# A change to a kernel

A Trainium2 kernel in Tile for eight cores. Each change is traced through the code before it is run; then its result is given, and at the end why.

## The inputs

From the reference program:

~~~python
D_MODEL = 1024
BATCH = 1
SEQ = 1024
DEPTH = 1
HEAD_DIM = 64
SWA_Q_HEADS = 8
SWA_KV_HEADS = 2
SWA_GROUP = SWA_Q_HEADS // SWA_KV_HEADS
WINDOW = 128
FOX_HEADS = 4
MLA_HEADS = 4
MLA_Q_RANK = 256
MLA_KV_RANK = 128
MLA_NOPE_DIM = 64
MLA_ROPE_DIM = 32
MLA_V_DIM = 64
ROPE_THETA = 10000.0
REL_BUCKETS = 32
REL_MAX_DIST = 128
D_FF = 2816
CONV_WIDTH = 3
Q_BLOCK = 128
EPS = 1e-6
NEG_INF = -1e30
SWA_WIDTH = SWA_Q_HEADS * HEAD_DIM
FOX_WIDTH = FOX_HEADS * HEAD_DIM
MLA_WIDTH = MLA_HEADS * MLA_V_DIM
MIX_WIDTH = SWA_WIDTH + FOX_WIDTH + MLA_WIDTH
SWA_COLS = (SWA_Q_HEADS + 2 * SWA_KV_HEADS) * HEAD_DIM
FOX_COLS = 3 * FOX_HEADS * HEAD_DIM + FOX_HEADS
MLA_COLS = MLA_Q_RANK + MLA_KV_RANK + MLA_ROPE_DIM
IN_COLS = SWA_COLS + FOX_COLS + MLA_COLS
MLA_QK_DIM = MLA_NOPE_DIM + MLA_ROPE_DIM
kernel_name = "hymba_swa_fox_mla_convffn_trunk"
_drawn_inputs = setup_float32
def setup_float32(seed: int = 0) -> dict:
    key = jax.random.key(0)
    ks = jax.random.split(key, 20)
    L, D = DEPTH, D_MODEL
    f32 = jnp.float32
    def nrm(k, shape, scale):
        return jax.random.normal(k, shape, f32) * scale
    def gain(k, shape):
        return 1.0 + 0.05 * jax.random.normal(k, shape, f32)
    return {
        "x": jax.random.normal(ks[0], (BATCH, SEQ, D), f32),
        "attn_pre_norm": gain(ks[1], (L, D)),
        "w_in": nrm(ks[2], (L, D, IN_COLS), D ** -0.5),
        "forget_bias": 2.0 + 0.5 * jax.random.normal(ks[3], (L, FOX_HEADS), f32),
        "swa_sinks": nrm(ks[4], (L, SWA_Q_HEADS), 0.5),
        "rel_bias": nrm(ks[5], (REL_BUCKETS, SWA_Q_HEADS), 0.5),
        "q_latent_norm": gain(ks[6], (L, MLA_Q_RANK)),
        "w_uq": nrm(ks[7], (L, MLA_Q_RANK, MLA_HEADS * MLA_QK_DIM), MLA_Q_RANK ** -0.5),
        "kv_latent_norm": gain(ks[8], (L, MLA_KV_RANK)),
        "w_ukv": nrm(ks[9], (L, MLA_KV_RANK, MLA_HEADS * (MLA_NOPE_DIM + MLA_V_DIM)), MLA_KV_RANK ** -0.5),
        "group_norm": gain(ks[10], (L, MIX_WIDTH)),
        "w_out": nrm(ks[11], (L, MIX_WIDTH, D), MIX_WIDTH ** -0.5),
        "attn_post_norm": gain(ks[12], (L, D)),
        "ffn_pre_norm": gain(ks[13], (L, D)),
        "w_up": nrm(ks[14], (L, D, 2 * D_FF), D ** -0.5),
        "conv_w": nrm(ks[15], (L, CONV_WIDTH, 2 * D_FF), CONV_WIDTH ** -0.5),
        "conv_b": nrm(ks[16], (L, 2 * D_FF), 0.02),
        "w_down": nrm(ks[17], (L, D_FF, D), D_FF ** -0.5),
        "ffn_post_norm": gain(ks[18], (L, D)),
    }
def setup_float32(seed=0):
    import zlib
    import numpy as np
    out = dict(_drawn_inputs(seed))
    spreads = {}
    factors = {'swa_sinks': 8.0, 'q_latent_norm': 2.715, 'conv_b': 3.423}
    for name, (base, spread) in spreads.items():
        noise = np.random.default_rng([zlib.crc32(name.encode()), seed]).standard_normal(out[name].shape)
        drawn = base * np.exp(spread * noise) if base else spread * noise
        out[name] = __import__('jax').numpy.asarray(drawn.astype(out[name].dtype))
    for name, factor in factors.items():
        out[name] = (out[name] * factor).astype(out[name].dtype)
    return out
def setup_inputs():
    return {k: jnp.asarray(v).astype(jnp.bfloat16) for k, v in setup_float32(0).items()}
~~~

## The kernel

This version passes the check below. Parts that the changes do not touch are left out, as marked.

~~~python
import math
import ml_dtypes
import numpy as np
import concourse.bass as bass
from concourse import mybir
from concourse.libnrt import (
    PhysicalAddress,
    get_dma_mask_from_physical,
    logical_to_physical_core_id,
)
from concourse.replica_groups import get_cc_xor_peer_info
AF = mybir.ActivationFunctionType
ALU = mybir.AluOpType
AX = mybir.AxisListType
BF = mybir.dt.bfloat16
F32 = mybir.dt.float32
EPS = 1e-6
NEG = -1e30
RG = [list(range(8))]
HALF = 1408
NT = 11
def input_shard_spec():
    every = ("core_a", "core_b", "hbm")
    return {"rel_bias": (None, every), "swa_sinks": (None, every)}
def _bucket(d):
    me = 16
    dd = max(d, 0)
    if dd < me:
        return dd
    lr = np.log(np.float32(dd) / np.float32(me)) / np.float32(math.log(128 / me))
    return min(me + int(np.float32(lr) * np.float32(16)), 31)
def _consts():
# ... lines 33 to 46 left out
    for u in range(384):
        for base, d in ((0, 255 - u), (384, u - 127)):
            if 0 <= d < 128:
                oh[_bucket(d), base + u] = 1.0
            else:
                oh[32, base + u] = NEG
    pos = np.arange(1024, dtype=np.float32)
# ... lines 54 to 60 left out
    return c.reshape(128, -1).astype(bf), oh.astype(bf), tab
def _narrow(mask, n):
    out = 0
    while mask and out.bit_count() < n:
        low = mask & -mask
        out |= low
        mask &= ~low
    return out
def kernel(tc, ins, outs):
# ... lines 70 to 76 left out
    V, S, P, T = nc.vector, nc.scalar, nc.gpsimd, nc.tensor
    SYNC = mybir.DependencyInfo(mybir.DependencyClass.Sync, mybir.DependencyReason.DATA)
    with (
        tc.tile_pool(name="sb", bufs=1) as sb,
        tc.tile_pool(name="wk", bufs=2) as wk,
        tc.tile_pool(name="pp", bufs=8, space=bass.MemoryType.PSUM) as pp,
        tc.tile_pool(name="dr", bufs=1, space=bass.MemoryType.DRAM) as dr,
    ):
        def ps(shape, dt=F32):
            return pp.tile(shape, dt, tag="bank", name="bank")
        def mm(o, l, r, start, stop):
            return T.matmul(o, l, r, start=start, stop=stop)
        def pace(dma, on):
            tc.add_manual_dep(dma.ins, on.ins.name, SYNC, reason="pace")
        def rstd(o, i, tmp, scale=1.0):
            S.activation(tmp, i, AF.Ln, bias=EPB[:], scale=scale)
            S.activation(o, tmp, AF.Exp, scale=-0.5)
        def rows(name):
            return ins[name][0].rearrange("(a p) -> a p", p=128)
        def warm(n):
            d = ps([128, 512])
            for _ in range(n):
                mm(d[:], WZ[:, 0:128], WZ[:], True, True)
        pid = nc.partition_id()
        par = pid % 2
        XR = sb.tile([128, 1024], BF, name="XR", tag="xr")
        nc.sync.dma_start(out=XR[:], in_=ins["x"][0, bass.ds(pid * 128, 128), :])
        CB = sb.tile([128, 7, 128], BF, name="CB")
        cbv = cb_d[:, :].rearrange("p (a b) -> p a b", a=7)
        IDN = CB[:, 0, :]
        G0 = sb.tile([8, 128], BF, name="G0")
        G1 = sb.tile([3, 128], BF, name="G1")
        REL = sb.tile([33, 1], BF, name="REL")
        WZ = sb.tile([128, 512], BF, name="WZ")
        V.memset(WZ[:], 0.0)
        V.memset(REL[32:33], 1.0)
        EPB = sb.tile([128, 1], F32, name="EPB")
        V.memset(EPB[:], EPS)
        G = sb.tile([128, 128], BF, name="G")
        V.memset(G[:], 0.0)
        S.dma_start(out=CB[:, 0:1], in_=cbv[:, 0:1])
        nc.sync.dma_start(out=G0[0:8], in_=rows("attn_pre_norm"))
        OH = sb.tile([33, 768], BF, name="OH")
        S.dma_start(out=OH[:], in_=oh_d[:, :])
# ... lines 121 to 123 left out
        WAF = sb.tile([128, 8, 1536], BF, name="WAF", tag="wbig")
        WA, WF = WAF[:, :, 0:768], WAF[:, :, 768:1536]
        WM = sb.tile([128, 8, 416], BF, name="WM")
# ... lines 127 to 129 left out
        WL = sb.tile([128, 8, 4], BF, name="WL")
        FBB = sb.tile([128, 4], BF, name="FBB")
        SKB = sb.tile([128, 1], BF, name="SKB")
# ... lines 133 to 139 left out
        S1 = sb.tile([128, 8, F1], BF, name="S1", tag="s1")
        R1 = sb.tile([128, 8, F1], BF, name="R1")
        S2 = sb.tile([128, 8, F2], BF, name="S2", tag="s2")
        R2 = sb.tile([128, 8, F2], BF, name="R2")
        OM = sb.tile([128, 2, 8, 66], BF, name="OM")
        MX = sb.tile([128, 2, 8, 66], BF, name="MX")
        H2 = sb.tile([128, 2, 2, 8, 66], BF, name="H2")
        YR = sb.tile([128, 2, 512], BF, name="YR")
        OUT = sb.tile([128, 2, 512], BF, name="OUT")
        GB = dr.tile([8, 64, 1024], BF, name="GB")
        GS = (R1[:, :, 0:256], R2[:, :, 0:256])
# ... lines 151 to 156 left out
        KC = sb.tile([128, 4, 128], BF, name="KC")
        for a, v in enumerate((1 / 1024, 1 / 256, 1 / 128, 1.0)):
            P.memset(KC[:, a], v)
        WKR = sb.tile([128, 8, 96], BF, name="WKR", tag="wkr")
        P.memset(WKR[:], 0.0)
        WQR = sb.tile([128, 2, 4, 96], BF, name="WQR")
        P.memset(WQR[:], 0.0)
        nc.sync.dma_start(out=WM[:], in_=wv[:, :, 1540:1956])
        ROPE = sb.tile([96, 4, 128], F32, name="ROPE", tag="yg")
        nc.sync.dma_start(out=ROPE[64:96], in_=tab_d[:, :, bass.ds(pid * 128, 128)])
        WUQ = sb.tile([128, 2, 384], BF, name="WUQ")
        WUK = sb.tile([128, 4, 128], BF, name="WUK")
# ... lines 169 to 174 left out
        with tc.collective(
            replica_groups=RG,
            shared_outs=[R1[:], R2[:], MX[:], H2[:, 1], YR[:], GB[:],],
            sems=13,
        ) as cc:
            man.__enter__()
            SQ = sb.tile([128, 1024], BF, name="SQ", tag="q2")
            ssq = sb.tile([128, 1], F32, name="ssq")
            rst = sb.tile([128, 1], F32, name="rst")
            XS = sb.tile([128, 1024], BF, name="XS", tag="xs")
            S.activation(SQ[:], XR[:], AF.Square, accum_out=ssq[:])
            rstd(rst[:], ssq[:], ssq[:], 1 / 1024)
            GT0 = sb.tile([128, 8], F32, name="GT0")
# ... lines 188 to 190 left out
            GT = sb.tile([128, 128], F32, name="GT")
            def gain(a, n, w):
                return GT[:, a : a + n].unsqueeze(2).to_broadcast([128, n, w])
            warm(2)
            for hh in range(2):
                V.tensor_scalar(XS[:, hh * 512 : (hh + 1) * 512], XR[:, hh * 512 : (hh + 1) * 512], rst[:], None, ALU.mult)
            HT = sb.tile([128, 8, 128], BF, name="HT")
            pxa = ps([128, 5, 128], BF)
# ... lines 199 to 204 left out
            for k in range(5, 8):
                S.activation(HT[:, k], pxb[:, k - 5], AF.Copy, scale=GT0[:, k : k + 1])
            RB = sb.tile([33, 128], BF, name="RB")
            V.tensor_copy(RB[:], REL[:].to_broadcast([33, 128]))
            VB = sb.tile([128, 768], BF, name="VB")
            pqs = []
            for b in range(2):
# ... lines 212 to 217 left out
                if b == 0:
                    for hh in range(2):
                        pb = ps([128, 384])
                        mm(pb[:], RB[:], OH[:, hh * 384 : (hh + 1) * 384], True, True)
                        V.tensor_copy(VB[:, hh * 384 : (hh + 1) * 384], pb[:])
                    VD = dr.tile([128, 768], BF, name="VD")
                    nc.sync.dma_start(out=VD[:], in_=VB[:])
                    BQ = sb.tile([128, 256], BF, name="BQ")
                    BT = sb.tile([128, 256], BF, name="BT")
# ... lines 227 to 235 left out
            z = sb.tile([128, 4], F32, name="z")
            az = sb.tile([128, 4], F32, name="az")
            ez = sb.tile([128, 4], F32, name="ez")
            lz = sb.tile([128, 4], F32, name="lz")
            lf = sb.tile([128, 4], F32, name="lf")
            s1e = S1[0:64].rearrange("p (a b) f -> p a b f", b=2)
            S.activation(s1e[:, 0:2, 0, 0:128], pqs[0][0:64], AF.Copy, scale=0.125)
            S.activation(s1e[:, 0:2, 1, 0:128], pqs[0][64:128], AF.Copy, scale=0.125)
            V.tensor_scalar(s1e[:, 2:4, 0, 0:128], pqs[1][0:64], 0.125, None, ALU.mult)
            V.tensor_scalar(s1e[:, 2:4, 1, 0:128], pqs[1][64:128], 0.125, None, ALU.mult)
            S.activation(S1[0:64, 0:4, 128:256], pk[0:64].unsqueeze(1).to_broadcast([64, 4, 128]), AF.Copy)
            V.tensor_tensor(z[:], pL[:], FBB[:], ALU.add)
            S.activation(az[:], z[:], AF.Abs)
            S.activation(ez[:], az[:], AF.Exp, scale=-1.0)
            S.activation(lz[:], ez[:], AF.Ln, bias=1.0)
            S.activation(S1[0:64, 4:8, 128:256], pk[64:128].unsqueeze(1).to_broadcast([64, 4, 128]), AF.Copy)
            V.tensor_copy(S1[:, 0:4, 256:320], pw[:, 0:64].unsqueeze(1).to_broadcast([128, 4, 64]))
            V.scalar_tensor_tensor(lf[:], z[:], 0.0, lz[:], ALU.min, ALU.subtract)
            V.tensor_copy(S1[:, 0:4, 320], lf[:])
            V.tensor_tensor(S1[:, 0:4, 321], lf[:], S1[:, 0:4, 320], ALU.subtract)
            last1 = V.tensor_copy(S1[:, 4:8, 256:320], pw[:, 64:128].unsqueeze(1).to_broadcast([128, 4, 64]))
            i1 = cc.remote_dma_broadcast_einops(R1[:], S1[:], remote_sem=cc.sems[0], rearrange="R P S F -> S P R F")
            trig1 = cc.last_trigger
            pace(nc.sync.dma_start(out=BQ[:], in_=bass.AP(VD[:].tensor, 127, [[767, 128], [1, 256]])), last1)
            pace(nc.sync.dma_start(out=BT[:], in_=bass.AP(VD[:].tensor, 384 + 127, [[767, 128], [1, 256]])), last1)
# ... lines 261 to 263 left out
            XC = sb.tile([128, 1024], BF, name="XC", tag="xr")
            XH = sb.tile([4, 1024], BF, name="XH", tag="xh")
            for q in range(2):
                pace(nc.sync.dma_start(out=XC[64 * q : 64 * q + 64], in_=ins["x"][0, bass.ds(pid * 64 + 512 * q, 64), :]), last1)
                first = pid * 64 + 510 if q else (pid * 64 + 1022) % 1024
                nc.sync.dma_start(out=XH[2 * q : 2 * q + 2], in_=ins["x"][0, bass.ds(first, 2), :])
            for a, nm in ((8, "attn_post_norm"), (16, "ffn_pre_norm")):
# ... lines 271 to 285 left out
            FLG = sb.tile([128, 1], F32, name="FLG")
# ... lines 287 to 294 left out
            GT1 = sb.tile([128, 3], F32, name="GT1")
# ... lines 296 to 302 left out
            LSQ = sb.tile([128, 3, 128], BF, name="LSQ")
# ... lines 304 to 314 left out
            RS = sb.tile([128, 2, 128], F32, name="RS", tag="rs")
            rstd(RS[:], pst[:], RS[:])
            cc.wait_inc(cc.sems[0], i1, acquire=[R1[:]])
            VA1 = sb.tile([128, 8, 128], BF, name="VA1")
            VA2 = sb.tile([128, 8, 128], BF, name="VA2")
            T1 = sb.tile([128, 8, 128], BF, name="T1", tag="q2")
            T2 = sb.tile([128, 8, 128], BF, name="T2")
            TK = sb.tile([128, 8, 128], BF, name="TK", tag="tk")
            one8 = sb.tile([128, 8], F32, name="one8")
# ... lines 324 to 333 left out
            SKF = sb.tile([128, 1], F32, name="SKF")
            V.tensor_copy(SKF[:], SKB[:])
            sc8 = sb.tile([128, 8], F32, name="sc8")
            f8 = sb.tile([128, 4, 8], F32, name="f8")
            m1 = sb.tile([128, 8], F32, name="m1")
            m2 = sb.tile([128, 8, 2], F32, name="m2")
            P1 = sb.tile([128, 8, 256], BF, name="P1", tag="p1t")
            PO, PTs, PA = {}, {}, {}
            def p1_(g):
                PA[g] = ps([128, 2, 256])
                for a in range(2):
                    i = 2 * g + a
                    b0 = 128 if i == 0 else 0
                    mm(PA[g][:, a, b0:256], R1[:, i, 0:128], R1[:, max(i - 1, 0) : i + 1, 128:256], True, True)
            def ttr(i):
                b0 = 128 if i == 0 else 0
                jk = wk.tile([128, 256], BF, name="jk", tag="jk")
                V.tensor_tensor_reduce(
                    jk[:, b0:256], PA[i // 2][:, i % 2, b0:256], BQ[:, b0:256], 1.0, SKF[:], ALU.add, ALU.max, m1[:, i : i + 1]
                )
            def p2_(g):
                p2 = ps([128, 2, 256])
                for a in range(2):
                    j = 2 * g + a
                    n = 256 if j < 7 else 128
                    mm(p2[:, a, 0:n], R1[:, j, 128:256], R1[:, j : j + n // 128, 0:128], True, False)
                    mm(p2[:, a, 0:n], IDN, BT[:, 0:n], False, True)
                if g < 3:
                    S.activation(P1[:, 2 * g : 2 * g + 2], p2[:], AF.Exp)
                else:
                    S.activation(P1[:, 6], p2[:, 0], AF.Exp)
                    S.activation(P1[:, 7, 0:128], p2[:, 1, 0:128], AF.Exp)
            RC = {}
            def pvs(g):
                po = ps([128, 4, 128])
                mm(po[:], CB[:, 2], R1[:, 4 * g : 4 * g + 4, 0:128], True, False)
                for a in range(4):
                    i = 4 * g + a
                    if i > 0:
                        mm(po[:, a], VA1[:, i - 1], P1[:, i - 1, 128:256], False, False)
                    mm(po[:, a], VA1[:, i], P1[:, i, 0:128], False, a == 3)
                RC["s", g] = po
            def rts(g):
                po = RC["s", g]
                rc = wk.tile([64, 4, 128], F32, name="rc", tag="rc")
                S.activation(rc[:], po[0:64], AF.Ln)
                S.activation(rc[:], rc[:], AF.Exp, scale=-1.0)
                RC["s", g] = (po, rc)
            def muls(g):
                po, rc = RC["s", g]
                V.tensor_tensor(
                    OM[64:128, g, :, 2:66],
                    po[64:128].rearrange("p a (b c) -> p (a b) c", b=2),
                    rc[:].rearrange("p a (b c) -> p (a b) c", b=2),
                    ALU.mult,
                )
            def c1(i):
                n = i + 1
                PA["c", i] = []
                for c in range(0, n, 4):
                    w = min(4, n - c)
                    pa = ps([128, 4, 128])
                    last = c + w == n
                    mm(pa[:, 0:w], R2[:, i, 0:128], R2[:, c : c + w, 128:256], True, not last)
                    if last:
                        mm(pa[:, w - 1], IDN, CB[:, 3], False, True)
                    PA["c", i].append((pa, w))
            def red(i, part=(0, 1)):
                ch = PA["c", i]
                if len(ch) == 1:
                    pa, w = ch[0]
                    V.tensor_reduce(T2[:, i, 99:100], pa[:, 0:w], AX.XY, ALU.max, negate=True)
                    return
                for q in part:
                    pa, w = ch[q]
                    V.tensor_reduce(m2[:, i, q : q + 1], pa[:, 0:w], AX.XY, ALU.max)
                if 1 in part:
                    P.tensor_scalar(T2[:, i, 99:100], m2[:, i, 0:1], m2[:, i, 1:2], -1.0, ALU.max, ALU.mult)
            def c1p():
                pa = ps([128, 4, 128])
                mm(pa[:, 0:2], R2[:, 1, 0:128], R2[:, 0:2, 128:256], True, False)
                mm(pa[:, 1], IDN, CB[:, 3], False, True)
                mm(pa[:, 2], R2[:, 0, 0:128], R2[:, 0, 128:256], True, False)
                mm(pa[:, 2], IDN, CB[:, 3], False, True)
                PA["c", 1] = pa
            def redp():
                pa = PA["c", 1]
                V.tensor_reduce(T2[:, 1, 99:100], pa[:, 0:2], AX.XY, ALU.max, negate=True)
                V.tensor_reduce(T2[:, 0, 99:100], pa[:, 2], AX.X, ALU.max, negate=True)
            PTR = {}
            def tTp():
                pt = ps([128, 2, 128], BF)
                for i in range(2):
                    T.transpose(pt[:, i], T2[:, i], IDN)
                PTR["p"] = pt
            def tCp():
                V.tensor_copy(R2[96:128, 0:2, 0:128], PTR["p"][96:128])
            def c2p():
                PT = wk.tile([128, 8, 128], BF, name="PT", tag="PT", bufs=3)
                pa = ps([128, 4, 128])
                for n, (j, i) in enumerate(((0, 1), (1, 1), (0, 0))):
                    mm(pa[:, n], R2[:, j, 128:256], R2[:, i, 0:128], True, j < i)
                    if j == i:
                        mm(pa[:, n], IDN, CB[:, 4], False, True)
                S.activation(PT[:, 0:3], pa[:, 0:3], AF.Exp)
                PTs[1] = PT
                PTs[0] = PT[:, 2:8]
            def tT(i):
                pt = ps([128, 128], BF)
                T.transpose(pt[:], T2[:, i], IDN)
                PTR[i] = pt
            def tC(i):
                V.tensor_copy(R2[96:128, i, 0:128], PTR[i][96:128])
            def c2(i):
                n = i + 1
                PTs[i] = wk.tile([128, 8, 128], BF, name="PT", tag="PT", bufs=3)
                for c in range(0, n, 4):
                    w = min(4, n - c)
                    pa = ps([128, 4, 128])
                    for j in range(c, c + w):
                        mm(pa[:, j - c], R2[:, j, 128:256], R2[:, i, 0:128], True, j < i)
                        if j == i:
                            mm(pa[:, j - c], IDN, CB[:, 4], False, True)
                    S.activation(PTs[i][:, c : c + w], pa[:, 0:w], AF.Exp)
            def pv_(i):
                g = i // 2
                if i % 2 == 1:
                    PO[g] = ps([128, 2, 128])
                for j in range(i + 1):
                    mm(PO[g][:, i % 2], VA2[:, j], PTs[i][:, j], j == 0, j == i)
                if i % 2 == 0:
                    rc = wk.tile([64, 2, 128], F32, name="rc2", tag="rc")
                    S.activation(rc[:], PO[g][64:128], AF.Ln)
                    S.activation(rc[:], rc[:], AF.Exp, scale=-1.0)
                    RC["c", g] = rc
            def mulc(g):
                V.tensor_tensor(
                    OM[0:64, g // 2, 4 * (g % 2) : 4 * (g % 2) + 4, 2:66],
                    PO[g][0:64].rearrange("p a (b c) -> p (a b) c", b=2),
                    RC["c", g][:].rearrange("p a (b c) -> p (a b) c", b=2),
                    ALU.mult,
                )
            RT = sb.tile([96, 2, 4, 128], F32, name="RT", tag="f4")
            RK = sb.tile([96, 3, 128], F32, name="RK")
# ... lines 478 to 480 left out
            LN = sb.tile([128, 3, 128], BF, name="LN")
# ... lines 482 to 487 left out
            mm(pF[:, 1], KC[:, 3], R1[:, :, 321], False, True)
            V.tensor_tensor_scan(sc8[:], one8[:], pF[:, 1], 0.0, ALU.mult, ALU.add)
            ttr(0)
            V.tensor_tensor(f8[:, 0], pF[:, 1], sc8[:], ALU.subtract)
# ... lines 492 to 511 left out
            mm(pvv[:], LN[:, 2], WUK[:, :, 64:128], True, True)
            S.activation(S2[0:64, 4:8, 0:128], pu[0:64], AF.Copy, scale=96 ** -0.5)
            S.activation(S2[0:64, 4:8, 128:256], pkn[0:64], AF.Copy)
            S.activation(S2[:, 4:8, 256:320], pvv[:], AF.Copy)
            s2e = S2[0:64, 0:4].rearrange("p (a b) f -> p a b f", b=2)
            V.tensor_tensor(RT[64:96, 0], pu[64:96], ROPE[64:96, 0:1].to_broadcast([32, 4, 128]), ALU.mult)
            V.tensor_tensor(RT[64:96, 1], pv[64:96], ROPE[64:96, 1:2].to_broadcast([32, 4, 128]), ALU.mult)
            P.tensor_tensor(
                S2[64:96, 4:8, 128:256],
                RK[64:96, 0:1].to_broadcast([32, 4, 128]),
                RK[64:96, 1:2].to_broadcast([32, 4, 128]),
                ALU.add,
            )
            P.tensor_tensor(S2[64:96, 4:8, 0:128], RT[64:96, 0], RT[64:96, 1], ALU.add)
            pfs = []
            for b in range(2):
# ... lines 528 to 533 left out
                p1_(2 + b)
            S.activation(s2e[:, :, 0, 0:128], pfs[0][0:64], AF.Copy, scale=0.125)
            S.activation(s2e[:, :, 1, 0:128], pfs[0][64:128], AF.Copy, scale=0.125)
            S.activation(s2e[:, :, 0, 128:256], pfs[1][0:64], AF.Copy)
            S.activation(s2e[:, :, 1, 128:256], pfs[1][64:128], AF.Copy)
            pfv = ps([128, 256])
            for k in range(8):
                mm(pfv[:], HT[:, k], WF[:, k, 512:768], k == 0, k == 7)
            last2 = S.activation(S2[:, 0:4, 256:320], pfv[:].rearrange("p (h d) -> p h d", h=4), AF.Copy)
            for i in range(4, 8):
                ttr(i)
            V.tensor_scalar(T1[:, :, 64], m1[:], -1.0, None, ALU.mult)
            S.activation(T1[:, :, 65], T1[:, :, 64], AF.Exp, bias=SKF[:])
            i2 = cc.remote_dma_broadcast_einops(R2[:], S2[:], remote_sem=cc.sems[1], rearrange="R P S F -> S P R F")
            trig2 = cc.last_trigger
            cc.wait_inc(cc.sems[1], i2, acquire=[R2[:]])
            WO = sb.tile([128, 8, 1024], BF, name="WO")
            wov = ins["w_out"][0].rearrange("(a c p) d -> a p c d", a=2, p=64)
            pace(nc.sync.dma_start(out=WO[0:64], in_=wov[1]), last2)
            pace(nc.sync.dma_start(out=WO[64:128], in_=wov[0]), last2)
            WU = sb.tile([128, 2, 8, HALF], BF, name="WU")
            wuvv = ins["w_up"][0].rearrange("(k p) c -> p k c", p=128)
            def load_up(a, b, on):
                for gu in range(2):
                    pace(
                        nc.sync.dma_start(
                            out=WU[:, gu, :, a * 128 : b * 128],
                            in_=wuvv[:, :, bass.ds(par * HALF + gu * 2816 + a * 128, (b - a) * 128)],
                        ),
                        on,
                    )
            XT = sb.tile([128, 2, 8, 66], BF, name="XT")
            pms = []
            for a in range(2):
                pm = ps([128, 4, 128], BF)
                pms.append(pm)
                for i in range(4):
                    T.transpose(pm[:, i], T1[:, 4 * a + i], IDN)
            S.activation(R1[64:96, 0:4, 0:128], pms[0][64:96], AF.Copy)
            V.tensor_copy(R1[64:96, 4:8, 0:128], pms[1][64:96])
            pkts = []
# ... lines 575 to 584 left out
            WD = sb.tile([128, NT, 1024], BF, name="WD", tag="wbig")
            wdv = ins["w_down"][0]
            def load_down(a, b, on):
                pace(
                    nc.sync.dma_start(
                        out=WD[:, a:b],
                        in_=wdv[bass.ds(par * HALF + a * 128, (b - a) * 128), :].rearrange("(t p) d -> p t d", p=128),
                    ),
                    on,
                )
            nh = sb.tile([128, 1], F32, name="nh")
            P.memset(nh[:], -0.5)
            GP2 = sb.tile([128, 512], BF, name="GP2")
            FOLD = sb.tile([128, 128], F32, name="FOLD")
            X1R = sb.tile([128, 2, 4, 128], BF, name="X1R", tag="xs")
            hops = {}
            def share(q):
                if q:
                    V.tensor_copy(OM[:, 1, 0, 0:2], OM[:, 0, 7, 64:66])
                hops["o", q] = V.tensor_copy(OM[:, q, 1:8, 0:2], OM[:, q, 0:7, 64:66])
                sem = cc.sems[2 + 9 * q]
                i3 = cc.remote_dma_broadcast_einops(MX[:, q], OM[:, q], remote_sem=sem, rearrange="R P S F -> S P R F")
                hops["i", q] = (sem, i3)
            def chain(q):
                st = {}
                def root(o, i, shape):
                    RL = sb.tile([128] + shape, F32, name="RL", tag="rs")
                    rstd(o, i, RL[:])
                def s0():
                    sem, i3 = hops["i", q]
                    cc.wait_inc(sem, i3, acquire=[MX[:, q]])
                    MQ = sb.tile([128, 8, 66], BF, name="MQ", tag="m2t")
                    V.tensor_tensor(MQ[:, 0:4], MX[:, q, 0:4], MX[:, q, 0:4], ALU.mult)
                    S.activation(MQ[:, 4:8], MX[:, q, 4:8], AF.Square)
                    MG = sb.tile([128, 8, 66], BF, name="MG", tag="tk")
                    V.tensor_tensor(MG[:, 0:4], MX[:, q, 0:4], gain(24, 4, 66), ALU.mult)
                    P.tensor_tensor(MG[:, 4:8], MX[:, q, 4:8], gain(28, 4, 66), ALU.mult)
                    st["MQ"], st["MG"] = MQ, MG
                def s1():
                    pn = ps([128, 2, 66])
                    for hh in range(2):
                        for c in range(8):
                            mm(pn[:, hh], CB[:, 5 if c // 4 == hh else 6], st["MQ"][:, c], c == 0, c == 7)
                    RN = sb.tile([128, 2, 66], BF, name="RN", tag="wkr")
                    root(RN[:], pn[:], [2, 66])
                    MN = sb.tile([128, 8, 66], BF, name="MN", tag="mn")
                    for hh in range(2):
                        V.tensor_tensor(
                            MN[:, 4 * hh : 4 * hh + 4],
                            st["MG"][:, 4 * hh : 4 * hh + 4],
                            RN[:, hh : hh + 1].to_broadcast([128, 4, 66]),
                            ALU.mult,
                        )
                    st["MN"] = MN
                def s2(halves=(0, 4)):
                    if halves[0] == 0:
                        st["ZQ"] = sb.tile([128, 8, 66], BF, name="ZQ", tag="z2t")
                        st["ZG"] = sb.tile([128, 8, 66], BF, name="ZG", tag="zg")
                    ZQ, ZG = st["ZQ"], st["ZG"]
                    for d0 in halves:
                        pz = ps([128, 4, 66])
                        for d in range(4):
                            for c in range(8):
                                mm(pz[:, d], WO[:, c, (d0 + d) * 128 : (d0 + d + 1) * 128], st["MN"][:, c], c == 0, c == 7)
                        S.activation(ZQ[:, d0 : d0 + 4], pz[:], AF.Square)
                        V.tensor_tensor(ZG[:, d0 : d0 + 4], pz[:], gain(8 + d0, 4, 66), ALU.mult)
                def s3():
                    pz2 = ps([128, 66])
                    RZ = sb.tile([128, 1, 66], BF, name="RZ", tag="rz")
                    for d in range(8):
                        mm(pz2[:], KC[:, 0], st["ZQ"][:, d], d == 0, d == 7)
                    root(RZ[:, 0], pz2[:], [66])
                    ZG = st["ZG"]
                    X1 = sb.tile([128, 8, 66], BF, name="X1", tag="x1")
                    XQ = sb.tile([128, 8, 66], BF, name="XQ", tag="m2t")
                    XG = sb.tile([128, 8, 66], BF, name="XG", tag="z2t")
                    for hh in range(2):
                        r = slice(4 * hh, 4 * hh + 4)
                        V.tensor_tensor(ZG[:, r], ZG[:, r], RZ[:].to_broadcast([128, 4, 66]), ALU.mult)
                    for hh in range(2):
                        r = slice(4 * hh, 4 * hh + 4)
                        V.tensor_tensor(X1[:, r], ZG[:, r], XT[:, q, r], ALU.add)
                        if hh == 0:
                            S.activation(XQ[:, r], X1[:, r], AF.Square)
                        else:
                            V.tensor_tensor(XQ[:, r], X1[:, r], X1[:, r], ALU.mult)
                    if q == 0:
                        P.tensor_tensor(XG[:, 0:4], X1[:, 0:4], gain(16, 4, 66), ALU.mult)
                        V.tensor_tensor(XG[:, 4:8], X1[:, 4:8], gain(20, 4, 66), ALU.mult)
                    else:
                        P.tensor_tensor(XG[:], X1[:], gain(16, 8, 66), ALU.mult)
                    st["X1"], st["XQ"], st["XG"] = X1, XQ, XG
                def s4():
                    px2 = ps([128, 66])
                    RX = sb.tile([128, 1, 66], BF, name="RX", tag="rx")
                    for d in range(8):
                        mm(px2[:], KC[:, 0], st["XQ"][:, d], d == 0, d == 7)
                    root(RX[:, 0], px2[:], [66])
                    if q == 0:
                        V.tensor_scalar(RX[:, 0, 0:2], RX[:, 0, 0:2], FLG[:], None, ALU.mult)
                    hops["h", q] = V.tensor_tensor(H2[:, 0, q], st["XG"][:], RX[:].to_broadcast([128, 8, 66]), ALU.mult)
                def s5():
                    for arm in tc.SwitchCoreId([mybir.EngineType.Pool], n=128):
                        p = get_cc_xor_peer_info(arm.logical, 1, node_id_4=arm.node_id_4)
                        cc.remote_dma(
                            H2[:, 1, q], H2[:, 0, q], remote_sem=cc.sems[3 + q],
                            pid=p.peer_pid, routing_id=p.peer_routing_id, dma_engine_mask=p.peer_dma_mask,
                        )
                    cc.wait_inc(cc.sems[3 + q], 16, acquire=[H2[:, 1, q]])
                def s6():
                    p1r = ps([64, 8, 128], BF)
                    for k in range(8):
                        T.transpose(p1r[:, k], st["X1"][:, k, 2:66], IDN)
                    S.activation(X1R[0:64, q], p1r[:, 0:4], AF.Copy)
                    S.activation(X1R[64:128, q], p1r[:, 4:8], AF.Copy)
                return [s0, s1, s2, s3, s4, s5, s6]
            A0 = chain(0)
            c1(3)
            c1(2)
            p2_(3)
            red(3)
            c1p()
            red(2)
            pvs(0)
            rts(0)
            tT(3)
            tC(3)
            redp()
            c2(3)
            S.activation(R2[96:128, 4:8, 128:256], pkts[1][96:128], AF.Copy)
            tT(2)
            tC(2)
            c2(2)
            tTp()
            tCp()
            muls(0)
            c2p()
            c1(7)
            red(7, (0,))
            pv_(3)
            pv_(2)
            red(7, (1,))
            mulc(1)
            pv_(1)
            pv_(0)
            c1(6)
            red(6, (0,))
            mulc(0)
            share(0)
            for a, b in ((0, 2), (2, 4), (4, 6)):
                load_up(a, b, hops["o", 0])
            red(6, (1,))
            tT(7)
            tC(7)
            pg = ps([128, 128], BF)
            T.transpose(pg[:], G[:], IDN)
            V.tensor_copy(GT[:], pg[:])
            pxc = ps([128, 8, 128], BF)
            for k in range(8):
                T.transpose(pxc[:, k], XC[:, k * 128 : (k + 1) * 128], IDN)
            pxh = ps([128, 8, 4], BF)
            for k in range(8):
                T.transpose(pxh[:, k], XH[:, k * 128 : (k + 1) * 128], IDN[0:4, 0:4])
            for q in range(2):
                S.activation(XT[:, q, :, 2:66], pxc[:, :, 64 * q : 64 * q + 64], AF.Copy)
            for q in range(2):
                V.tensor_copy(XT[:, q, :, 0:2], pxh[:, :, 2 * q : 2 * q + 2])
            c1(5)
            red(5)
            c2(7)
            pvs(1)
            tT(6)
            tC(6)
            A0[0]()
            c1(4)
            red(4)
            A0[1]()
            c2(6)
            rts(1)
            tT(5)
            tC(5)
            tT(4)
            tC(4)
            muls(1)
            A0[2]()
            A0[3]()
            c2(5)
            pv_(7)
            A0[4]()
            A0[5]()
            pv_(6)
            c2(4)
            mulc(3)
            pv_(5)
            pv_(4)
            mulc(2)
            share(1)
            load_up(6, 8, hops["h", 0])
            load_up(8, 11, hops["o", 1])
            load_down(0, 4, hops["o", 1])
            load_down(4, 8, hops["o", 1])
            load_down(8, 11, hops["o", 1])
            for c in range(2):
                pace(
                    nc.sync.dma_start(
                        out=GP2[64 * c : 64 * c + 64],
                        in_=ins["ffn_post_norm"][0:1, c * 512 : c * 512 + 512].to_broadcast([64, 512]),
                    ),
                    hops["o", 1],
                )
                P.tensor_tensor(FOLD[:, 64 * c : 64 * c + 64], CB[:, 0, 0:64], CB[:, 0, 64:128], ALU.add)
            warm(2)
            man.__exit__(None, None, None)
            rest = chain(1)
            AT = sb.tile([128, NT, 2, 128], BF, name="AT", tag="s1")
            YP = sb.tile([128, 2, 1024], BF, name="YP", tag="s2")
            PY = {}
            CV = {}
            def upm(q, t, gu):
                pu2 = ps([128, 2, 66])
                for k in range(8):
                    mm(pu2[:], WU[:, gu, k, t * 128 : (t + 1) * 128], H2[:, :, q, k], k == 0, k == 7)
                t1 = wk.tile([128, 2, 64], F32, name="cv", tag=f"cv{gu}", bufs=3)
                w0 = 35 + gu * 33 + t
                cb = 101 + gu * 11 + t
                S.activation(t1[:], pu2[:, :, 2:66], AF.Identity, bias=GT[:, cb : cb + 1], scale=GT[:, w0 + 22 : w0 + 23])
                CV[q, t, gu] = (pu2, t1, w0)
            def tap1(q, t, gu):
                pu2, t1, w0 = CV[q, t, gu]
                V.scalar_tensor_tensor(t1[:], pu2[:, :, 1:65], GT[:, w0 + 11 : w0 + 12], t1[:], ALU.mult, ALU.add)
            def tap0(q, t, gu):
                pu2, t1, w0 = CV[q, t, gu]
                t2 = wk.tile([128, 2, 64], BF, name="cw", tag=f"cw{gu}", bufs=10)
                V.scalar_tensor_tensor(t2[:], pu2[:, :, 0:64], GT[:, w0 : w0 + 1], t1[:], ALU.mult, ALU.add)
                CV[q, t, gu] = t2
            def gelu(q, t):
                gl = wk.tile([128, 128], BF, name="gl", tag="gl", bufs=4)
                S.activation(gl[:], CV[q, t, 0][:].rearrange("p a b -> p (a b)"), AF.Gelu_apprx_tanh)
                CV[q, t, 2] = gl
            def glu(q, t):
                gl = CV[q, t, 2]
                (P if q == 0 and t % 2 and t < 9 else V).tensor_tensor(AT[:, t, q], gl[:], CV[q, t, 1][:].rearrange("p a b -> p (a b)"), ALU.mult)
            def down(q, hh, ts):
                if ts[0] == 0:
                    PY[q, hh] = ps([128, 512])
                for t in ts:
                    mm(PY[q, hh][:], AT[:, t, q], WD[:, t, hh * 512 : (hh + 1) * 512], t == 0, t == NT - 1)
                if ts[-1] == NT - 1:
                    send(q, hh)
            YO = sb.tile([128, 2, 512], BF, name="YO", tag="x1o")
            def send(q, hh):
                cs = slice(hh * 512, (hh + 1) * 512)
                if q and hh == 0:
                    hops["y"] = V.tensor_copy(YP[64:128, q, cs], PY[q, hh][64:128])
                else:
                    S.activation(YP[64:128, q, cs], PY[q, hh][64:128], AF.Copy)
                if hh == 0:
                    return
                sem = cc.sems[5 + q]
                for arm in tc.SwitchCoreId([mybir.EngineType.Pool], n=128):
                    p = get_cc_xor_peer_info(arm.logical, 1, node_id_4=arm.node_id_4)
                    for h in range(2):
                        cc.remote_dma(
                            YR[h * 64 : h * 64 + 64, q], YP[64:128, q, h * 512 : h * 512 + 512], remote_sem=sem,
                            pid=p.peer_pid, routing_id=p.peer_routing_id, dma_engine_mask=p.peer_dma_mask,
                        )
                cc.wait_inc(sem, 32, acquire=[YR[:, q]])
                if q:
                    V.tensor_copy(YO[0:64, q], PY[q, 0][0:64])
                else:
                    S.activation(YO[0:64, q], PY[q, 0][0:64], AF.Copy)
                S.activation(YO[64:128, q], PY[q, 1][0:64], AF.Copy)
            FN = {}
            def final_a(q):
                ys = wk.tile([128, 2], F32, name="ys", tag="ys")
                YS = sb.tile([128, 512], BF, name="YS", tag="f4")
                YG = sb.tile([128, 512], BF, name="YG", tag="yg")
                YJ = sb.tile([128, 512], F32, name="YJ", tag="q2")
                E = V if q else P
                E.tensor_tensor(YS[:], YO[:, q], YR[:, q], ALU.add)
                FN[q] = (YG, YJ, ys, YS)
                if q:
                    final_s(q)
                E.tensor_tensor(YG[:], YS[:], GP2[:], ALU.mult)
            def final_s(q):
                YG, YJ, ys, YS = FN[q]
                if q == 0:
                    S.activation(YJ[:], YS[:], AF.Square, accum_out=ys[:, 0:1])
                    return
                S.activation(YJ[:, 0:352], YS[:, 0:352], AF.Square, accum_out=ys[:, 0:1])
                V.scalar_tensor_tensor(YJ[:, 352:512], YS[:, 352:512], 1.0, YS[:, 352:512], ALU.mult, ALU.mult, accum_out=ys[:, 1:2])
            def final_b(q):
                YG, YJ, ys, YS = FN[q]
                yt = wk.tile([128, 1], F32, name="yt", tag="yt")
                yr = wk.tile([128, 1], F32, name="yr", tag="yr")
                pss = ps([128, 1])
                for f in range(q, -1, -1):
                    mm(pss[:], FOLD[:], ys[:, f : f + 1], f == q, f == 0)
                if q == 0:
                    V.tensor_scalar(yt[:], pss[:], 1 / 1024, EPS, ALU.mult, ALU.add)
                    P.tensor_tensor(yr[:], yt[:], nh[:], ALU.pow)
                else:
                    S.activation(yt[:], pss[:], AF.Ln, bias=EPB[:], scale=1 / 1024)
                    S.activation(yr[:], yt[:], AF.Exp, scale=-0.5)
                FN[q] = (YG, YJ, yr)
            def final_c(q):
                YG, YJ, yr = FN[q]
                x1f = X1R[:, q].rearrange("p a b -> p (a b)")
                if q == 0:
                    P.tensor_tensor(YJ[:], YG[:], yr[:].to_broadcast([128, 512]), ALU.mult)
                    P.tensor_tensor(OUT[:, q], YJ[:], x1f, ALU.add)
                    return
                for f in range(2):
                    cs = slice(f * 256, f * 256 + 256)
                    V.scalar_tensor_tensor(OUT[:, q, cs], YG[:, cs], yr[:], x1f[:, cs], ALU.mult, ALU.add)
            def gather(q):
                for arm in tc.SwitchCoreId([mybir.EngineType.Pool], n=128):
                    me = arm.logical % 8
                    src = logical_to_physical_core_id(arm.logical, arm.node_id_4)
                    dst = logical_to_physical_core_id(arm.logical - me, arm.node_id_4)
                    mask = _narrow(get_dma_mask_from_physical(src, dst), 8)
                    d = PhysicalAddress.from_phys(dst)
                    to = dict(pid=d.pnc, routing_id=d.rid, dma_engine_mask=mask)
                    if q == 0:
                        if me != 0:
                            for c in range(2):
                                cc.remote_dma(GB[me, :, c * 512 : c * 512 + 512], OUT[64 * c : 64 * c + 64, q], remote_sem=cc.sems[9], **to)
                        else:
                            cc.wait_inc(cc.sems[9], 112, acquire=[GB[:]])
                    else:
                        for f in range(2):
                            if me != 0:
                                cc.remote_dma(GS[f][:, me], OUT[:, q, f * 256 : f * 256 + 256], remote_sem=cc.sems[10 + 2 * f], **to)
                            else:
                                cc.wait_inc(cc.sems[10 + 2 * f], 56, acquire=[GS[f]])
            outg = out[0].rearrange("(h a p) d -> h a p d", h=2, a=8)
            outv = out[0].rearrange("(h a p) (c d) -> h c a p d", h=2, a=8, p=64, c=2)
            def store(q):
                with tc.If(pid == 0):
                    for c in range(2):
                        d = nc.sync.dma_start(out=outv[q, c, 0], in_=OUT[64 * c : 64 * c + 64, q])
                        if q == 0:
                            pace(d, hops["y"])
                    if q == 0:
                        nc.sync.dma_start(out=outg[q, 1:8], in_=GB[1:8])
                        return
                    for f in range(2):
                        for c in range(2):
                            nc.sync.dma_start(
                                out=outv[q, c, 1:8, :, f * 256 : f * 256 + 256].rearrange("a p d -> p a d"),
                                in_=GS[f][64 * c : 64 * c + 64, 1:8],
                            )
            order = tc.manual_schedule(
                engines={mybir.EngineType.PE, mybir.EngineType.DVE, mybir.EngineType.Activation}
            )
            order.__enter__()
            def tail(q, t):
                down(q, 0, [t])
                down(q, 1, [t])
            R = rest
            B0 = {3: lambda: R[0](), 8: lambda: (R[4](), R[5](), S.preload_act_table(AF.Gelu_apprx_tanh))}
            B1 = {
                4: lambda: R[1](),
                5: lambda: R[2]((0,)),
                6: lambda: R[3](),
            }
            B2 = {5: lambda: R[2]((4,))}
            LATE = {
                1: lambda: A0[6](),
                13: lambda: R[6](),
                16: lambda: final_a(0),
                17: lambda: final_s(0),
                18: lambda: final_b(0),
                19: lambda: (final_c(0), gather(0)),
            }
            GELU = {8: (0, 1, 2), 9: (3, 4, 5), 10: (6, 7, 8), 11: (9, 10)}
            TAIL = {10: (0, 1), 11: (2, 3, 4), 12: (5, 6, 7), 13: (8, 9, 10)}
            def at(d, t):
                if t in d:
                    d[t]()
            for t in range(2 * NT):
                q, u = divmod(t, NT)
                gs = GELU.get(t, (t - 1,) if NT < t < 2 * NT - 1 else ())
                if t == 2 * NT - 1:
                    tap0(1, u - 1, 1)
                    gelu(1, u - 1)
                    glu(1, u - 1)
                upm(q, u, 0)
                at(B0, t)
                for v in gs[:2]:
                    gelu(*divmod(v, NT))
                tap1(q, u, 0)
                if 0 < t < 2 * NT - 1:
                    tap0(*divmod(t - 1, NT), 1)
                tap0(q, u, 0)
                for v in gs[:2]:
                    glu(*divmod(v, NT))
                upm(q, u, 1)
                at(B1, t)
                for v in TAIL.get(t, (t - 4,) if t > 14 else ()):
                    tail(*divmod(v, NT))
                at(B2, t)
                for v in gs[2:]:
                    gelu(*divmod(v, NT))
                    glu(*divmod(v, NT))
                tap1(q, u, 1)
                at(LATE, t)
            tap0(1, NT - 1, 1)
            gelu(1, NT - 1)
            glu(1, NT - 1)
            S.preload_act_table_set("natural_log_exp_and_others")
            for hh in range(2):
                down(1, hh, range(NT - 4, NT - 1))
            down(1, 0, [NT - 1])
            down(1, 1, [NT - 1])
            store(0)
            order.__exit__(None, None, None)
            final_a(1)
            final_b(1)
            final_c(1)
            gather(1)
        store(1)
~~~

## The check

Each version is built for the chip and then run in the instruction-level simulator with its race detector on. The run must end, and the outputs must be finite and agree with the reference within bounds. A version can fail by a data race, a semaphore race, a deadlock, NaN or inf, wrong values, a read of memory that it has not written, or a refusal by the build. The simulator fills memory that was never written with NaN and refuses most reads of bytes that still belong to an earlier tile. Tile gives a tile its slot at its first write; tiles of one tag take their slots in the order in which the code first writes them, while other ready work may be reordered; a deadlock over slots is found when the kernel is built. The race detector takes semaphore waits and drains, with what follows from them, as order. Queue order serves between TensorE's matmuls and transposes, except in the row-tile case below; on another engine it does not order a compute instruction's write after an earlier compute instruction's read, whatever the distance. It also counts as data races, when nothing orders them, two engines on one PSUM bank and 32-partition quadrant, reads included; two matmuls from different row tiles of one tiling mode into one bank and quadrant; and two Pool instructions in which different Q7 cores both read or both write the same 16 partitions, the cores being counted from each operand's start partition. A wait on an engine's compute instruction covers its earlier compute instructions. Most reads of SBUF or PSUM bytes last written under another tensor's name are refused, padding included.

## Change 1, to the kernel above

~~~diff
--- before.py
+++ after.py
@@ -834,8 +834,10 @@
             YO = sb.tile([128, 2, 512], BF, name="YO", tag="x1o")
             def send(q, hh):
                 cs = slice(hh * 512, (hh + 1) * 512)
-                if q and hh == 0:
-                    hops["y"] = V.tensor_copy(YP[64:128, q, cs], PY[q, hh][64:128])
+                if q:
+                    m = (288, 176)[hh]
+                    hops["y"] = V.tensor_copy(YP[64:128, q, hh * 512 : hh * 512 + m], PY[q, hh][64:128, 0:m])
+                    S.activation(YP[64:128, q, hh * 512 + m : hh * 512 + 512], PY[q, hh][64:128, m:512], AF.Copy)
                 else:
                     S.activation(YP[64:128, q, cs], PY[q, hh][64:128], AF.Copy)
                 if hh == 0:
@@ -861,7 +863,8 @@
                 YG = sb.tile([128, 512], BF, name="YG", tag="yg")
                 YJ = sb.tile([128, 512], F32, name="YJ", tag="q2")
                 E = V if q else P
-                E.tensor_tensor(YS[:], YO[:, q], YR[:, q], ALU.add)
+                for cs in (slice(0, 352), slice(352, 512)) if q else (slice(0, 512),):
+                    E.tensor_tensor(YS[:, cs], YO[:, q, cs], YR[:, q, cs], ALU.add)
                 FN[q] = (YG, YJ, ys, YS)
                 if q:
                     final_s(q)
@@ -902,7 +905,7 @@
                     me = arm.logical % 8
                     src = logical_to_physical_core_id(arm.logical, arm.node_id_4)
                     dst = logical_to_physical_core_id(arm.logical - me, arm.node_id_4)
-                    mask = _narrow(get_dma_mask_from_physical(src, dst), 8)
+                    mask = _narrow(get_dma_mask_from_physical(src, dst), 8 + 8 * q)
                     d = PhysicalAddress.from_phys(dst)
                     to = dict(pid=d.pnc, routing_id=d.rid, dma_engine_mask=mask)
                     if q == 0:
@@ -916,7 +919,7 @@
                             if me != 0:
                                 cc.remote_dma(GS[f][:, me], OUT[:, q, f * 256 : f * 256 + 256], remote_sem=cc.sems[10 + 2 * f], **to)
                             else:
-                                cc.wait_inc(cc.sems[10 + 2 * f], 56, acquire=[GS[f]])
+                                cc.wait_inc(cc.sems[10 + 2 * f], 112, acquire=[GS[f]])
             outg = out[0].rearrange("(h a p) d -> h a p d", h=2, a=8)
             outv = out[0].rearrange("(h a p) (c d) -> h c a p d", h=2, a=8, p=64, c=2)
             def store(q):
~~~

### Trace

1. The diff, in order.
 - `send`, q=1: each of `PY[1,0]` and `PY[1,1]`, partitions 64:128, is now copied to `YP[64:128, 1]` by Vector and Scalar together. The split is at column 288 for hh=0 and 176 for hh=1. `hops["y"]` is assigned for both hh.
 - `final_a`: the `YS` add becomes two adds (0:352, 352:512) for q=1. For q=0 it stays one add over 0:512.
 - `gather`: the mask limit goes from 8 to `8 + 8 * q`, so 8 for q=0 and 16 for q=1.
 - `gather`, q=1: the wait on `sems[10]` and `sems[12]` goes from 56 to 112.

2. Coverage of `YP`. For hh=0, m=288: V writes `YP[64:128, 1, 0:288]` from PSUM columns 0:288, and S writes 288:512 from 288:512. For hh=1, m=176: V writes 512:688 from 0:176, and S writes 512+176=688 to 1024 from 176:512. Widths are 288+224=512 and 176+336=512, with no gap and no overlap. The outgoing copies read `YP[64:128, q, 0:512]` and 512:1024, so every byte is written under the name `YP` first. For q=0 the `else` keeps the old copy over `cs`, which is still defined.

3. Legality. V and S both read PSUM fp32 and write bf16 to SBUF. The narrow-write rule for PSUM concerns PSUM destinations only. Partitions 64:128 start on a quadrant. Each V copy has one PSUM input. Nothing here is refused.

4. Do V and S meet in one bank and quadrant? `PY[1,0]` is one bank, and both engines read quadrants 2 and 3 of it. The Trainium skill's PSUM page says that two readers of one bank and quadrant on different engines collide, even at disjoint columns. So unordered reads would be a race. The kernel is not raw code, though: both operands are slices of one tile, and Tile's bank overlap tracker serialises any same-bank pair of two engines within a tensor. It therefore puts a semaphore wait on the S copy behind the V copy. `s2` has the same shape, with `S.activation(ZQ..., pz[:])` and then `V.tensor_tensor(ZG..., pz[:], ...)` on one bank. The same holds for `PY[1,1]`. The question closes on that tracker.

5. Can those added waits form a cycle under `manual_schedule`? The traced order on V is copy PY10, copy PY11, then `YO[0:64]` from `PY[1,0][0:64]`. On S it is copy PY10, copy PY11, then `YO[64:128]` from `PY[1,1][0:64]`. Waits: S-PY10 on V-PY10; S-PY11 on V-PY11; V-YO on S-PY10, at most; S-YO on V-PY11, at most. Every wait points to an instruction earlier in the code, and each queue follows the code. PE's last matmuls `down(1, 0, [10])` and `down(1, 1, [10])` come before their readers. There is no cycle.

6. PE against the readers. `send(1,0)` runs after `PY[1,0]` has its stop matmul at t=10. `down(1,1,[10])` then writes `PY[1,1]`, another tile and so another bank. `PY[1,1]` is read only after its own t=10. These are true dependencies.

7. Remote sends of `YP`. The trigger for each half now depends on a V and an S write. Both are traced before `cc.remote_dma`, and Tile gathers both writers. The wait stays 32 for two transfers, so 16 each with `peer_dma_mask`; neither line changed.

8. `hops["y"]`. Its one reader is `pace(d, hops["y"])` in `store(0)`, called after `down(1, 1, [NT - 1])`. It now names the V copy of hh=1, which comes one V instruction later but still before `store(0)`. The paced DMA reads `OUT[.., 0]` and that V copy does not depend on the DMA. No cycle, and no missing key.

9. `final_a(1)`. V adds `YO[:, 1, 0:352] + YR[:, 1, 0:352]`, then 352:512, for 352+160=512 columns. All inputs start at partition 0, so the quadrant hang condition does not arise. Does a reader see `YS` early? `S.activation(YJ[:, 0:352], YS[:, 0:352])` needs the first add. The V `scalar_tensor_tensor` at 352:512 and `YG` need the second or both. These are overlaps Tile sees on the tile, same-engine ones included. `final_a(0)` runs one Pool add over 0:512, as before.

10. `YS` slot, tag `f4`, one buffer. The q=1 tile takes it at the first add, after the q=0 tile's Pool and Scalar readers, traced at t=16 and 17. The second add writes the same tile. Nothing changes in slot order.

11. Counts in `gather`. For q=0 the limit is 8: 7 senders × 2 transfers × 8 = 112, matching the unchanged wait on `sems[9]`. That shows that the increment equals the number of engines in the mask. For q=1 before: 7 × 1 × 8 = 56 per f. After, with 16 bits: 7 × 16 = 112 per f, on `sems[10]` and `sems[12]`. Both sides moved together. No other line uses 10 or 12: `2 + 9*q` gives 2 and 11, `3 + q` gives 3 and 4, `5 + q` gives 5 and 6.

12. Does every mask to core 0 hold 16 engines? `_narrow` stops when `mask` is empty, so a mask of 8 for some distant core would give 8 increments. The sum would stay under 112 and core 0 would hang. The printed lines fix at least 8 for every pair. They fix 16 for the xor-1 peer, where `wait_inc(..., 16)` goes with one transfer. The Trainium skill gives each NeuronCore 16 SDMA engines, and says that the engine chosen determines the route; it does not say that a pair of cores is limited to a subset. This stays the one open point, with 16 the likely width.

13. Shape over 16 engines: `OUT[:, 1, f*256:...]` has 128 partitions, so 8 per engine, and destination `GS[f][:, me]` has 128 as well. 112 is the full sum of all increments, so core 0 cannot pass early with some data missing. The stores of `GS[f][.., 1:8]` follow that wait. `GS` and its acquire are unchanged.

14. Weighing. Splits cover exactly, added waits are acyclic, and the counts agree. The riskiest new access is the Scalar read of `PY[1, hh][64:128, m:512]` beside Vector's read in one bank, closed by the tracker on the tile `PY[q, hh] = ps([128, 512])`. The remaining doubt is a mask narrower than 16 for some core, which would appear as a hang. The forecast is a pass.

Verdict before the run: it passes the check (chance of passing: 83 in 100).

### Result

The version deadlocked.

~~~text
concourse.bass_interp.DeadlockException: Deadlock detected!
 Core 0 deadlocked waiting for Sem96 (barrier_Pool_Activation_PE_DVE_SP_gather), sem=3 is_ge 4 in instruction I-6108
 Core 0 deadlocked waiting for Sem97 (barrier_Pool_Activation_PE_DVE_SP_release), sem=0 is_ge 1 in instruction I-6102
~~~

## Trying a fix

Step 12 names this fault. The message shows core 0 alone: on Sem96 its barrier has 3 of 4 arrivals, likely because the engine that needs `GS` still waits for 112. Raising the limit to 16 cannot widen a narrower mask. The wait has to sum the real mask widths.

~~~diff
--- before.py
+++ after.py
@@ -920,5 +920,14 @@
                                 cc.remote_dma(GS[f][:, me], OUT[:, q, f * 256 : f * 256 + 256], remote_sem=cc.sems[10 + 2 * f], **to)
                             else:
-                                cc.wait_inc(cc.sems[10 + 2 * f], 112, acquire=[GS[f]])
+                                count = sum(
+                                    _narrow(
+                                        get_dma_mask_from_physical(
+                                            logical_to_physical_core_id(arm.logical + r, arm.node_id_4), src
+                                        ),
+                                        8 + 8 * q,
+                                    ).bit_count()
+                                    for r in range(1, 8)
+                                )
+                                cc.wait_inc(cc.sems[10 + 2 * f], count, acquire=[GS[f]])
             outg = out[0].rearrange("(h a p) d -> h a p d", h=2, a=8)
             outv = out[0].rearrange("(h a p) (c d) -> h c a p d", h=2, a=8, p=64, c=2)
~~~

Core 0 now announces, for each half, the sum of the widths of the seven masks that the senders themselves compute, with the same functions and limit. No increment is missing or left over. In the arm with `me` 0, `src` is the destination of all seven. The new risk is a mask width for which a transfer adds some other number than its set bits, or a second fault behind the deadlock. Counts that differ between arms are padded at the join. Chance of passing: 88 in 100.

The patched version passed the check.

The run confirms the count: with the same masks and ceiling, summing their real widths lets core 0 finish. It does not show how wide each mask is, nor whether any exceeds 8, and the patched version was not run on a chip. The patch cures the fault and gives up no part of the change. The fixed 112 on `sems[9]` needs no mending while that ceiling stays 8.

## Why change 1 failed

`_narrow` only removes bits, so its second argument is a ceiling, while `wait_inc` announces an exact total. `wait_inc` holds no engine, but later reads of `GS[f]` and the kernel's end wait for that total. Before the change, the ceiling of 8 cut every sender to one width, which made 56 exact. A chip using these masks would hang too, since the Trainium skill's page on debugging hangs lists unsatisfiable semaphore waits as a cause.

The trace in hindsight. Step 12 reached the right place and asked the right question, then settled it by assumption: "with 16 the likely width". The 16 SDMA engines per core and the xor-1 peer's `wait_inc(cc.sems[3 + q], 16, ...)` say nothing about the other routes to core 0. Step 11's "Both sides moved together" is false: the wait became a fixed 112, while the senders' side only had a cap raised.

The printed code gave the warning. The exchange with the peer uses `p.peer_dma_mask` whole, whereas the gather passes each pair's mask through `_narrow(..., 8)`, which suggests masks of unequal width cut to a common size. Step 12 itself recalls that the engine chosen determines the route, a reason for masks that depend on the pair.

Step 13's "112 is the full sum of all increments" is false too: it is the sum only if every mask has 16 bits. Its "so 8 per engine" fails likewise for a sender whose mask is narrower. Its remark that core 0 cannot pass early is true but leaves out the opposite danger, never passing. Step 14 named the hang correctly but ranked it as remaining doubt. Its "the counts agree" is false, and the riskiest change was this count, not the Scalar read that it names. The `YP` and `YS` splits, cleared in steps 2 to 10, stand in the patched version, which passed.

To carry over. When a change raises the cap on a per-route DMA engine mask together with a fixed semaphore count, establish the mask width for every sender to that receiver, or compute the count from those masks. A cap does not guarantee that many increments, and a width seen on the neighbour's route does not carry over.
